# A change to a kernel

A Trainium2 kernel in raw Bass. Each change is traced through the code before it is run; then its result is given, and at the end why.

## The inputs

From the reference program:

~~~python
D_MODEL = 1024
BATCH = 1
SEQ = 256
DEPTH = 2
HEAD_DIM = 64
ATTN_HEADS = 8
ATTN_WIDTH = ATTN_HEADS * HEAD_DIM
GLA_HEADS = 4
GLA_DK = 64
GLA_DV = 128
GLA_K_WIDTH = GLA_HEADS * GLA_DK
GLA_V_WIDTH = GLA_HEADS * GLA_DV
GLA_GATE_RANK = 16
GLA_TAU = 16.0
GLA_CHUNK = 64
MIX_WIDTH = ATTN_WIDTH + GLA_V_WIDTH
IN_WIDTH = 3 * ATTN_WIDTH + 2 * GLA_K_WIDTH + 2 * GLA_V_WIDTH + GLA_GATE_RANK
D_FF = -(-8 * D_MODEL // (3 * 256)) * 256
ROPE_THETA = 500000.0
ROPE_DIM = HEAD_DIM // 4
DILATED_PATTERNS = ((128, 1), (512, 4), (2048, 16))
N_PATTERNS = len(DILATED_PATTERNS)
N_KEYS = DILATED_PATTERNS[0][0] // DILATED_PATTERNS[0][1] + 1
Q_BLOCK = 128
RMS_EPS = 1e-6
F32 = jnp.float32
DEPTH_2 = 1
N_HEADS_FOX = 8
N_HEADS_MOBA = 8
FOX_WIDTH = N_HEADS_FOX * HEAD_DIM
MOBA_WIDTH = N_HEADS_MOBA * HEAD_DIM
MIX_WIDTH_2 = FOX_WIDTH + MOBA_WIDTH
IN_WIDTH_2 = 3 * FOX_WIDTH + 3 * MOBA_WIDTH + N_HEADS_FOX
MOBA_BLOCK = 256
MOBA_TOPK = 3
MOBA_Q_CHUNK = 64
TOP_K = 4
def setup_inputs(seed=0):
    out = dict(first_inputs(seed))
    for name, value in second_inputs(seed + 1).items():
        if name != "x":
            out[name + "_2"] = value
    return out
def setup_inputs(seed=0):
    import zlib
    import numpy as np
    out = dict(_drawn_inputs(seed))
    spreads = {}
    factors = {'b_ada_2': 4.525,
     'g_pre_mix_2': 6.004,
     'g_post_mix_2': 5.861,
     'b_forget_2': 8.0,
     'rel_bias_2': 3.91,
     'g_pre_ffn_2': 2.726,
     'g_post_ffn_2': 8.0,
     'b_router_2': 6.478,
     'b_gate_up_2': 8.0,
     'b_down_2': 52.876}
    for name, (base, spread) in spreads.items():
        noise = np.random.default_rng([zlib.crc32(name.encode()), seed]).standard_normal(out[name].shape)
        drawn = base * np.exp(spread * noise) if base else spread * noise
        out[name] = jnp.asarray(drawn.astype(out[name].dtype))
    for name, factor in factors.items():
        out[name] = (out[name] * factor).astype(out[name].dtype)
    return out
~~~

## The kernel

This version passes the check below. Parts that the changes do not touch are left out, as marked.

~~~python
from contextlib import ExitStack
import concourse.bass as bass
import numpy as np
from concourse import mybir
P = 128
S = 256
T = S // P
D = 1024
KD = D // P
L = 2
HD = 64
AH = 8
AW = AH * HD
GH, GDV = 4, 128
GK = GH * HD
GR = 16
TAU = 16.0
F = 2816
FB = F // P
# ... lines 20 to 29 left out
SCALE = HD ** -0.5
# ... lines 31 to 35 left out
BANK = 512
SLOT = 4096
DENSE_SLOTS = 3
RING = 6
IN_CHUNKS, OUT_CHUNKS = 6, 2
GU_CHUNKS = FB // 2
DN_BLOCKS = 3
DN_CHUNKS = -(-FB // DN_BLOCKS)
# ... lines 44 to 67 left out
def constants():
# ... lines 69 to 87 left out
    for t in range(T):
        to = slice(0, P) if t == 0 else slice(P, 3 * P)
# ... lines 90 to 111 left out
    order = part // 2 * NE + e
    c["before_pair"][:] = order[:, None] < order[None, :]
    c["odd"][:, 0] = 2 * LEAD + part % 2
# ... lines 115 to 120 stand in the diff
    ht_act=6, ht_dve=6, gains_ready=1, post_gains=32, gate_weights=48,
    q_proj=1, q_raw=1, q_rot=1, q_ready=1, k_proj=1, k_raw=1, k_rot=1, k_ready=1,
    v_proj=1, v_ready=1, gqk_proj=1, gqk_ready=1, low_proj=1, low_ready=1, z_proj=1, z_step=3,
    decay_sum=1, gv_proj=1, gv_ready=1, gr_proj=1, gr_ready=1,
    scores=AH, logits=AH, probs=AH, probs_t=AH, probs_ready=AH, attended=AH, attn_out=1,
# ... lines 126 to 132 stand in the diff
)
PERG = dict(
    sel_ready=1, selected=1, gathered=2, xt_act=1, xt_dve=1, wt_t=1, wt_ready=1, gu_ready=2, gu_drained=2, clipped=2,
# ... lines 136 to 139 left out
MIX_AT, MIX_TILE = (1, OUT_CHUNKS + 1), (OUT_CHUNKS, OUT_CHUNKS + 1)
DN_TAIL = DN_CHUNKS - 2
DN_AT, DN_TILE = [n + 1 + (n >= DN_TAIL) for n in range(DN_CHUNKS)], (DN_TAIL + 1, DN_CHUNKS + 1)
PRE_MIX, ATTN, GLA, POST_MIX, PRE_FFN, POST_FFN = range(6)
IN_ORDER_2 = (0, 1, 2, 3, 5, 4)
USED_2 = [("q_proj", L, 1), ("k_proj", L, 1), ("v_proj", L, 1), ("q_proj", L, 2), ("v_proj", L, 2)]
# ... lines 146 to 152 stand in the diff
def times(ap, axis, n):
    return ap.unsqueeze(axis).broadcast_to(tuple(ap.shape[:axis]) + (n,) + tuple(ap.shape[axis:]))
def program(nc, A, const, out):
    ctx = ExitStack()
    with ctx:
# ... lines 158 to 167 left out
        HT = sb("HT", [P, KD, S])
        ring = sb("ring", [P, RING, SLOT])
        K = sb("K", [P, NCONST])
        arena = sb("arena", [P, FB * S])
        gla = sb("gla", [P, 7 * 1024])
# ... lines 173 to 179 left out
        LOW = sb("LOW", [GR, S])
# ... lines 181 to 187 left out
        PA, PB, PC, PD = (pb(n) for n in ("PA", "PB", "PC", "PD"))
        def k_(name, rows=P):
# ... lines 190 to 193 left out
        QRAW, KRAW = (ar(1024 * n, 1024).rearrange("p (b s) -> p b s", s=S) for n in (0, 1))
        QT = ar(2048, 1024).rearrange("p (b s) -> p b s", s=S)
        KT = ar(3072, 2048).rearrange("p (h s) -> p h s", s=S)
        gl = lambda a, n: gla[:, a:a + n]
        V = [ar(5120, AW), gl(6656, AW)]
        GKT = gl(0, 1024).rearrange("p (h s) -> p h s", s=S)
        GQ, GB, DIFF, EDEC = (gl(1024 + 512 * n, 512).rearrange("p (a s) -> p a s", a=2) for n in range(4))
        LA = EDEC
        QE = gl(3072, 1024).rearrange("p (u a s) -> p u a s", u=2, a=2)
        KE = ring[:, 5, 1024:3072].rearrange("p (u h s) -> p u h s", u=2, s=S)
        GV, GRS = (gl(4096 + 1024 * n, 1024).rearrange("p (t n) -> p t n", t=T) for n in (0, 1))
        MERGED = ring[:, 5, 0:T * GH * P].rearrange("p (t h n) -> p t h n", t=T, h=GH)
        ACROSS = gl(6144, 512).rearrange("p (h n) -> p h n", h=GH)
# ... lines 207 to 212 stand in the diff
        ASUM = ring[:, 5, 0:3 * D]
        JUNK = [gl(FB * S, D), prob[:, :, :].rearrange("p a n -> p (a n)")[:, 0:D]]
        MINMAX, SUM, RSUM = (soft[:, n, :] for n in range(3))
        QF, KF, VF = (ar(0, 1024).rearrange("p (b s) -> p b s", s=S), ar(1024, 2048).rearrange("p (h s) -> p h s", s=S),
                      [ar(3072 + AW * t, AW) for t in range(T)])
        r5 = lambda a, n: ring[:, 5, a:a + n]
        GATES = [r5(3 * D, D), r5(2 * D, D)]
        QB, KB, VB = (r5(0, 1024).rearrange("p (b s) -> p b s", s=S), r5(1024, 2048).rearrange("p (h s) -> p h s", s=S),
                      [r5(3072 + AW * t, AW) for t in range(T)])
        BIAS_B = gl(0, AH * 3 * P).rearrange("p (h n) -> p h n", h=AH)
        BIAS_F = gl(AH * 3 * P, AH * 3 * P).rearrange("p (h n) -> p h n", h=AH)
# ... lines 224 to 262 left out
        S_ = {}
# ... lines 264 to 280 left out
        wfull = [sem(f"weights_loaded_{s}") for s in range(DENSE_SLOTS)]
# ... lines 282 to 286 left out
        def upto(name, l, k):
            return S_[name], l * PER[name] + k
# ... lines 289 to 292 left out
            return (eng.value_load(items[0:1, LISTED:LISTED + 1], min_val=1, max_val=MIXED),
                    eng.value_load(items[0:1, LISTED + 1:LISTED + 2], min_val=0, max_val=SAME))
# ... lines 295 to 304 stand in the diff
            return stat[:, row, 8 * ev + a:8 * ev + b]
        def of_head(blocks, r):
            return blocks[r * HD:(r + 1) * HD].rearrange("p (a r) s -> p a r s", r=2)[:, :, r, :]
        def attention(h):
            n = h % AH
            q, k, val, bias, pair = (QF, KF, VF, BIAS_F, PC) if h < AH else (QB, KB, VB, BIAS_B, PB)
            return q[:, n // 2, :], k[:, n, :], [x[:, n * HD:(n + 1) * HD] for x in val], bias[:, n, :], pair
        block = ctx.enter_context(nc.Block())
# ... lines 313 to 319 stand in the diff
                return [(w(name)[:, :, n * S:(n + 1) * S], h * KD * S, KD, S)
                        for h, name in enumerate(("w_gate", "w_up"))]
            else:
                n = DN_BLOCKS * (i - IN_CHUNKS - OUT_CHUNKS - GU_CHUNKS)
                rows, width = min(DN_BLOCKS, FB - n), D
                src = w("w_down")[:, n:n + rows, :]
                if rows == 1:
                    return [(src[:, :, h * BANK:(h + 1) * BANK], h * BANK, 1, BANK) for h in range(2)]
            h = rows // 2
            return [(src[:, 0:h, :], 0, h, width), (src[:, h:rows, :], h * width, rows - h, width)]
        @block.sync
        def _(sp):
            sp.dma_start(X[:, :, :], A["x"][0].rearrange("(t p) d -> p t d", p=P)).then_inc(x_loaded, 16)
            with sp.Fori(0, L) as l:
                for i in range(CHUNKS):
                    s = i % DENSE_SLOTS
                    if i >= DENSE_SLOTS:
                        sp.wait_ge(*upto(USED[i - DENSE_SLOTS][0], l, USED[i - DENSE_SLOTS][1]))
                    else:
                        sp.wait_ge(*upto("dn_done", l, DN_AT[DN_CHUNKS - DENSE_SLOTS + i]))
# ... lines 340 to 342 left out
            for i in range(IN_CHUNKS + OUT_CHUNKS):
                s = i % DENSE_SLOTS
                if i >= DENSE_SLOTS:
                    sp.wait_ge(*upto(*USED_2[i - DENSE_SLOTS]))
                else:
                    sp.wait_ge(*upto("dn_done", L, DN_AT[DN_CHUNKS - DENSE_SLOTS + i]))
                name, n = ("w_in_2", IN_ORDER_2[i]) if i < IN_CHUNKS else ("w_out_2", i - IN_CHUNKS)
                src = A[name][0].rearrange("(c p) n -> p c n", p=P)[:, :, n * BANK:(n + 1) * BANK]
                for h in range(2):
                    rows = slice(h * KD // 2, (h + 1) * KD // 2)
# ... lines 353 to 364 left out
            def load_slot(n, src, wait):
                sp.wait_ge(*wait)
                s, rows = EXPERT_SLOT[n % RING], src.shape[1]
# ... lines 368 to 404 left out
        def _(pool):
# ... lines 406 to 425 left out
            with pool.Fori(0, L) as l:
# ... lines 427 to 434 left out
                nc.gpsimd.memset(ring[:, 5, 0:3072], 0.0).then_inc(S_["zeros_set"], 1)
                row = lambda name: A[name][bass.ds(l, 1), :]
                pool.dma_start(WLOW[:, :, :], A["w_in"][bass.ds(l, 1), :, IN_CHUNKS * BANK:]
                               .rearrange("l (c p) n -> p (l c) n", p=P)).then_inc(S_["gate_weights"], 16)
                pool.dma_start(WGU[:, :], A["gla_w_gate_up"][bass.ds(l, 1), :, :].rearrange("l r n -> (l r) n")) \
                    .then_inc(S_["gate_weights"], 16)
                pool.dma_start(BGATE[:, :], row("gla_b_gate").rearrange("l (a p) -> p (l a)", p=P),
                               allow_slow_non_contiguous=True) \
                    .then_inc(S_["gate_weights"], 16)
# ... lines 444 to 449 stand in the diff
                    for r in range(2):
                        last = nc.gpsimd.tensor_tensor(of_head(KE[:, n % 2], r), of_head(GKT, r),
                                                       EDEC[r * HD:(r + 1) * HD], ALU.mult)
# ... lines 453 to 466 left out
            for n in range(2):
                pool.dma_start(ADAROWS[:, n * D:(n + 1) * D], A["b_ada_2"][0:1, (3 * n + 2) * D:(3 * n + 3) * D]
                               .broadcast_to((P, D))).then_inc(ada_rows_loaded, 16)
            pool.dma_start(POSTG[:, 0, :], A["g_post_mix_2"].broadcast_to((P, D))).then_inc(gates_loaded, 16)
            pool.dma_start(POSTG[:, 1, :], A["g_post_ffn_2"].broadcast_to((P, D))).then_inc(gates_loaded, 16)
# ... lines 472 to 490 left out
        def _(act):
# ... lines 492 to 510 left out
            def square(src, t, ev, done):
                A_(JUNK[t], src, ACT.Square, scale=D ** -0.5, accum_out=st(0, ev, t, t + 1)).then_inc(S_[done], 1)
# ... lines 513 to 519 left out
            def fill_ht(l, n):
                for half in range(2):
# ... lines 522 to 526 left out
                    for b in range(2):
                        c, src = 4 * half + b, (PA, PB)[half][:, 0, b * S:(b + 1) * S]
                        if l is not L:
                            last = A_((HTC if n == 2 else HT)[:, c, :], src, ACT.Copy, scale=GC[:, n * KD + c:n * KD + c + 1])
                        elif n == 1:
                            last = A_(HT[:, c, :], src, ACT.Copy)
                        else:
                            last = A_(HT[:, c, :], src, ACT.Identity, scale=cols[:, n, c:c + 1], bias=cols[:, n + 1, c:c + 1])
                    last.then_inc(S_["ht_act"], 1)
# ... lines 536 to 542 stand in the diff
                act.wait_ge(*upto("hidden_t", l, i + 1))
                A_(ACTC[:, 2 * i:2 * i + 2, :].rearrange("p f s -> p (f s)"), PB[:, i % 2, :], ACT.Copy) \
                    .then_inc(S_["hidden_coarse"], 1)
            def softmax_exp(h, e, at):
                for t in range(T):
                    part = e[:, 0:P] if t == 0 else e[:, P:3 * P]
                    last = A_(part, part, ACT.Exp, scale=-1.0, bias=MINMAX[:, at + t * AH:at + t * AH + 1],
                              accum_out=SUM[:, at + t * AH:at + t * AH + 1])
                last.then_inc(S_["probs"], 1)
            def decay(l, n):
                act.wait_ge(*upto("gla_diff", l, n + 1))
                A_(DIFF[:, :, :], DIFF[:, :, :], ACT.Abs).then_inc(S_["gla_abs"], 1)
                act.wait_ge(*upto("gla_abs", l, n + 1))
                if n:
                    act.wait_ge(*upto("gla_qe", l, n))
                    act.wait_ge(*upto("gla_ke", l, n))
                A_(EDEC[:, :, :], DIFF[:, :, :], ACT.Exp, scale=-1.0 / TAU).then_inc(S_["gla_decay"], 1)
            act.wait_ge(x_loaded, 16)
            for t in range(T):
# ... lines 562 to 581 stand in the diff
                    last = A_(DIFF[:, a, :], PA[:, 1, a * S:(a + 1) * S], ACT.Abs, bias=BGATE[:, a:a + 1])
                last.then_inc(S_["z_step"], 1)
                act.wait_ge(*upto("z_step", l, 1))
# ... lines 585 to 595 stand in the diff
                    if h + 1 < LEVELS:
                        decay(l, h + 1)
                    act.wait_ge(*upto("probs_t", l, h + 1))
                    if h >= 2:
                        act.wait_ge(*upto("attended", l, h - 1))
                    A_(prob[:, 2 + h % 2, :], PA[:, h % 2, 0:3 * P], ACT.Copy).then_inc(S_["probs_ready"], 1)
                act.wait_ge(*upto("attn_out", l, 1))
                for t in range(T):
                    last = A_(ar(AW * t, AW), XN[:, t, 0:AW], ACT.Square, scale=AW ** -0.5, accum_out=st(0, ATTN, t, t + 1))
                last.then_inc(S_["sq_attn"], 1)
# ... lines 606 to 615 stand in the diff
                    act.wait_ge(*upto("gu_done", l, i + 1))
                    if i:
                        act.wait_ge(*upto("act_done", l, i))
# ... lines 619 to 627 stand in the diff
                A_(modc[:, bass.ds(l, 1), :], PC[:, 0:1, 0:2 * KD], ACT.Copy).then_inc(S_["ada_cols"], 1)
            fill_ht(L, 0)
            def take(pair, done, n, q, k, val, zeros):
                if q is not None:
                    act.wait_ge(*upto("q_proj", L, n))
                    A_(q.rearrange("p b s -> p (b s)"), banks(pair), ACT.Copy, scale=-SCALE).then_inc(S_["q_ready"], 1)
                elif k is not None:
                    act.wait_ge(*upto("k_proj", L, n))
# ... lines 636 to 638 left out
                    last.then_inc(S_["k_ready"], 1)
                else:
                    act.wait_ge(*upto("v_proj", L, n))
                    for t in range(T):
                        last = A_(val[t], pair[:, t, :], ACT.Copy)
                    last.then_inc(S_["v_ready"], 1)
            def take_flipped(n):
                act.wait_ge(flipped_done, n + 1)
                act.wait_ge(gates_biased, 1)
                A_(BIAS_B.rearrange("p h n -> p (h n)")[:, n * D:(n + 1) * D], banks(PD), ACT.Copy).then_inc(bias_b_ready, 1)
# ... lines 649 to 652 left out
            A_(LF[:, 1], LF[:, 1], ACT.Exp, scale=-1.0).then_inc(forget_step, 1)
# ... lines 654 to 656 left out
            A_(DIST, PD[0:AH, 0, :], ACT.Copy).then_inc(dist_copied, 1)
# ... lines 658 to 666 left out
            for h in range(2 * AH):
# ... lines 668 to 672 left out
                A_(prob[:, 2 + h % 2, :], PA[:, h % 2, 0:3 * P], ACT.Copy).then_inc(S_["probs_ready"], 1)
# ... lines 674 to 681 left out
            A_(PARTED.rearrange("p u s -> p (u s)"), PA[:, 1, :], ACT.Copy).then_inc(parted, 1)
# ... lines 683 to 690 left out
            with act.Fori(0, mixed + same) as G:
                act.wait_ge(*pair_("wt_t", G, 1))
                A_(WT, PA[:, 0, 0:S], ACT.Copy).then_inc(S_["wt_ready"], 1)
                for x in range(2):
                    act.wait_ge(*pair_("clipped", G, x + 1))
                    A_(SIG, XG, ACT.Sigmoid, scale=ALPHA).then_inc(S_["sig_ready"], 1)
# ... lines 697 to 702 left out
                A_(YP[:, 0:BANK], PB[:, 0, :], ACT.Copy).then_inc(S_["yp_act"], 1)
            norms(L, 1, [pair_("combined", mixed + same, 0)] * T, POST_FFN, None)
        @block.vector
        def _(dve):
# ... lines 707 to 712 left out
            def normed(l, n, ev, t):
                dve.wait_ge(*upto("rstd_pre", l, T * n + t + 1))
                v.tensor_scalar(XN[:, t, :], X[:, t, :], st(2, ev, t, t + 1), None, ALU.mult).then_inc(S_["pre_ready"], 1)
# ... lines 716 to 726 left out
            def fill_ht(l, n):
                for half in range(2):
# ... lines 729 to 731 left out
                    for b in range(2):
# ... lines 733 to 738 left out
                        else:
                            last = v.tensor_scalar(HT[:, c, :], src, cols[:, n, c:c + 1], cols[:, n + 1, c:c + 1],
                                                   ALU.mult, ALU.add)
                    last.then_inc(S_["ht_dve"], 1)
            def fill_fine(l):
                dve.wait_ge(*upto("ht_dve", l, 6))
                dve.wait_ge(*upto("ht_act", l, 6))
                for c in range(KD):
                    pair, b = (PA, c) if c < KD // 2 else (PB, c - KD // 2)
# ... lines 748 to 753 stand in the diff
                v.tensor_tensor(rest, w, rounding, ALU.subtract).then_inc(S_["w_fine"], 1)
            def modulation(l, some):
                for s in some:
# ... lines 757 to 759 left out
                    if kc == 0:
                        ins = v.tensor_scalar(acc, w, cc[:, 1, kc:kc + 1], None, ALU.mult)
# ... lines 762 to 765 left out
            def hidden_fine(l, i):
                dve.wait_ge(*upto("hidden_coarse", l, i + 1))
                two = slice(2 * i, 2 * i + 2)
                v.tensor_tensor(ACTF[:, two, :].rearrange("p f s -> p (f s)"), PB[:, i % 2, :], ACTC[:, two, :].rearrange("p f s -> p (f s)"),
                                ALU.subtract).then_inc(S_["hidden_fine"], 1)
            def rope(l, raw, rot, cos, sin, tmp, add, ready):
                dve.wait_ge(const_loaded, 16)
                dve.wait_ge(*upto(ready[0] + "_raw", l, 1))
                v.tensor_tensor(tmp, raw, times(k_(cos), 1, 4), ALU.mult).then_inc(S_["dve_step"], 1)
                steps[0] += 1
                dve.wait_ge(*upto(ready[0] + "_rot", l, 1))
                dve.wait_ge(*upto("dve_step", l, steps[0]))
                then(l, v.tensor_tensor(raw, banks(rot).rearrange("p (b s) -> p b s", s=S), times(k_(sin), 1, 4),
                                        ALU.mult))
                add().then_inc(S_[ready], 1)
            def add_q():
                return v.tensor_tensor(QT, QT, QRAW, ALU.add)
            def add_k():
                for r in range(2):
                    rows = slice(r * HD, (r + 1) * HD)
# ... lines 786 to 799 left out
            def attended(l, at, pair, to):
                then(l, v.reciprocal(RSUM[:, at:at + T * AH], SUM[:, at:at + T * AH]))
                for t in range(T):
                    last = v.tensor_tensor(XN[:, t, to:to + AW].rearrange("p (h d) -> p h d", d=HD),
                                           pair[:, t, :].rearrange("p (h d) -> p h d", d=HD),
                                           times(RSUM[:, at + t * AH:at + (t + 1) * AH], 2, HD), ALU.mult)
                return last
            def difference(l, n):
                b = 2 << n
                view = GB.rearrange("p a s -> p (a s)").rearrange("p (m b) -> p m b", b=b)
                if n:
                    dve.wait_ge(*upto("gla_decay", l, n))
# ... lines 812 to 817 stand in the diff
                if n == LEVELS - 1:
                    last = v.tensor_copy(ACROSS, PB[:, 0, :].rearrange("p (h n) -> p h n", h=GH))
                else:
                    m = k_("level")[:, (n % LEVELS) * P:(n % LEVELS + 1) * P].bitcast(U32)
                    for t in range(T):
                        last = v.copy_predicated(MERGED[:, t], times(m, 1, GH),
                                                 PB[:, t, :].rearrange("p (h n) -> p h n", h=GH))
# ... lines 825 to 829 left out
                normed(0, 0, PRE_MIX, t)
            dve.wait_ge(ones_set, 1)
# ... lines 832 to 843 stand in the diff
                    last = v.tensor_scalar(LA[:, a, :], PA[:, 1, a * S:(a + 1) * S], BGATE[:, a:a + 1], 0.0,
                                           ALU.add, ALU.min)
                then(l, last)
                dve.wait_ge(*upto("z_step", l, 3))
                then(l, v.tensor_tensor(LA, LA, DIFF, ALU.subtract))
                for a in range(2):
                    last = v.tensor_tensor_scan(GB[:, a, :], ones[:, 0:1].broadcast_to((P, S)),
                                                LA[:, a, :], 0.0, ALU.mult, ALU.add)
# ... lines 852 to 865 stand in the diff
                        merge(l, n - 1)
                merge(l, LEVELS - 1)
                dve.wait_ge(*upto("attended", l, AH))
                attended(l, 0, PC, 0).then_inc(S_["attn_out"], 1)
# ... lines 870 to 873 left out
                for t in range(T):
                    last = v.tensor_tensor(XN[:, t, AW:D], PD[:, t, :], GRS[:, t, :], ALU.mult)
                dve.wait_ge(*upto("rstd_attn", l, 1))
                dve.wait_ge(*upto("attn_out", l, 1))
                for t in range(T):
                    last = v.tensor_scalar(XN[:, t, 0:AW], XN[:, t, 0:AW], st(2, ATTN, t, t + 1), None, ALU.mult)
                then(l, last)
                dve.wait_ge(*upto("rstd_gla", l, 1))
                for t in range(T):
                    w = XN[:, t, AW:D].rearrange("p (h n) -> p h n", n=GDV)
# ... lines 884 to 894 stand in the diff
                    if i >= 2:
                        dve.wait_ge(*upto("hidden_t", l, i - 1))
# ... lines 897 to 907 stand in the diff
                residual(l, 1, POST_FFN, PRE_MIX)
                assert steps[0] == PER["dve_step"], steps
# ... lines 910 to 938 left out
            v.tensor_tensor(LF[:, 0], LF[:, 0], LF[:, 1], ALU.subtract).then_inc(log_forget, 1)
            dve.wait_ge(forget_sums, 1)
            v.tensor_copy(LF[:, 2], PB[:, 0, 0:T * AH].rearrange("p (t h) -> p t h", t=T)).then_inc(forget_cum, 1)
# ... lines 942 to 960 left out
            attended(L, T * AH, PB, AW).then_inc(S_["mixed_ready"], 1)
# ... lines 962 to 1028 left out
            v.tensor_copy(items[0:1, 0:LISTED], PB[0:1, 0, 4:4 + LISTED]).then_inc(items_ready, 1)
# ... lines 1030 to 1048 left out
            with dve.Fori(0, mixed + same) as G:
                for x in range(2):
# ... lines 1051 to 1054 left out
                    v.scalar_tensor_tensor(XL, XL, 1.0, XG, ALU.add, ALU.mult).then_inc(S_["gated"], 1)
# ... lines 1056 to 1059 left out
                    v.tensor_tensor(ACTV, XL, SIG, ALU.mult).then_inc(S_["actv_ready"], 1)
# ... lines 1061 to 1066 left out
                v.tensor_copy(YP[:, BANK:D], PB[:, 1, :]).then_inc(S_["yp_dve"], 1)
            residual(L, 1, POST_FFN, None)
        @block.tensor
        def _(pe):
# ... lines 1071 to 1074 left out
            def transposes(l, n):
                for t in range(T):
# ... lines 1077 to 1080 left out
                    for c in range(KD):
                        pair, b = (PA, c) if c < KD // 2 else (PB, c - KD // 2)
# ... lines 1083 to 1087 left out
            def ht_ready(l, n, c):
                if c % 4 == 0:
                    pe.wait_ge(*upto("ht_act", l, 2 * n + c // 4 + 1))
                    pe.wait_ge(*upto("ht_dve", l, 2 * n + c // 4 + 1))
            def project_t(l, i, pair, done):
                w = weights(l, i)
                w = w.rearrange("p (c n) -> p c n", n=BANK)
                for b in range(4):
                    for c in range(KD):
                        if i == 0 and b == 0:
                            ht_ready(l, 0, c)
                        last = mm(pair[:, b // 2, (b % 2) * S:(b % 2 + 1) * S], w[:, c, b * P:(b + 1) * P],
                                  HT[:, c, :], start=c == 0, stop=c == KD - 1)
                last.then_inc(S_[done], 1)
            def project(l, i, pair, done):
                w = weights(l, i)
                w = w.rearrange("p (c n) -> p c n", n=BANK)
                for t in range(T):
                    for c in range(KD):
# ... lines 1107 to 1112 stand in the diff
                    w = weights(l, IN_CHUNKS + n).rearrange("p (c n) -> p c n", n=BANK)
                    for t in range(T):
                        for c in range(KD):
                            if n + t == 0:
                                ht_ready(l, 1, c)
                            last = mm((PC, PD)[t][:, n, :], HT[:, c, t * P:(t + 1) * P], w[:, c, :], start=c == 0,
                                      stop=c == KD - 1)
                        if t == T - 1 or n == OUT_CHUNKS - 1:
                            last.then_inc(S_["mix_done"], 1)
            def transpose_hidden(l, i):
# ... lines 1123 to 1129 left out
                last.then_inc(S_["hidden_t"], 1)
            def rotate(l, raw, pair, done):
                for b in range(2):
                    last = mm(pair[:, b, :], k_("rotate"), raw[:, 2 * b:2 * b + 2, :].rearrange("p b s -> p (b s)"),
                              start=True, stop=True)
                last.then_inc(S_[done], 1)
            def score(l, h, q=None, k=None):
                if h >= 2:
                    pe.wait_ge(*upto("logits", l, h - 1))
                q, k = (QT[:, h // 2, :], KT[:, h, :]) if q is None else (q, k)
                for t in range(T):
                    part = slice(0, P) if t == 0 else slice(P, 3 * P)
                    last = mm(PD[:, h % 2, part], q[:, t * P:(t + 1) * P], k[:, 0:(t + 1) * P],
                              start=True, stop=True)
                last.then_inc(S_["scores"], 1)
# ... lines 1145 to 1151 left out
            def attend(l, h, val=None, pair=PC):
                pe.wait_ge(*upto("probs_ready", l, h + 1))
                pt = prob[:, 2 + h % 2, :]
                to = slice(h % AH * HD, (h % AH + 1) * HD)
# ... lines 1156 to 1158 left out
                mm(pair[:, 1, to], pt[:, 2 * P:3 * P], val[1], start=False, stop=True).then_inc(S_["attended"], 1)
            def level(l, n):
                if n >= 0:
                    pe.wait_ge(*upto("gla_qe", l, n + 1))
# ... lines 1163 to 1165 left out
                for h in range(GH):
# ... lines 1167 to 1169 left out
                    for t in range(T):
                        cols = slice(t * P, (t + 1) * P)
                        last = mm(PB[:, t, h * P:(h + 1) * P], k[:, h, cols], q[:, h // 2, cols], start=True, stop=True)
                last.then_inc(S_["gla_scores"], 1)
# ... lines 1174 to 1177 left out
            pe.wait_ge(ones_set, 1)
            with pe.Fori(0, L) as l:
# ... lines 1180 to 1209 stand in the diff
                for h in range(AH):
                    if h + 1 < AH:
                        score(l, h + 1)
# ... lines 1213 to 1218 left out
                for h in range(GH):
                    cols = slice(h * P, (h + 1) * P)
                    mm(PD[:, 0, cols], MERGED[:, 0, h, :], GV[:, 0, cols], start=True, stop=True)
                    mm(PD[:, 1, cols], ACROSS[:, h, :], GV[:, 0, cols], start=True, stop=False)
                    last = mm(PD[:, 1, cols], MERGED[:, 1, h, :], GV[:, 1, cols], start=False, stop=True)
                last.then_inc(S_["gla_done"], 1)
# ... lines 1225 to 1232 stand in the diff
                        acc = (PD, PA)[i % 2][:, t, :].rearrange("p (u n) -> p u n", u=2)
                        rows = slice(t * P, (t + 1) * P)
                        for c in range(KD):
                            if i + t == 0:
                                ht_ready(l, 2, c)
# ... lines 1238 to 1244 stand in the diff
                    if i:
                        transpose_hidden(l, i - 1)
                tail, one, both = DN_BLOCKS * DN_TAIL, ((0,), (1,)), range(T)
                for tiles, blocks in (*((t, range(DN_BLOCKS)) for t in one), (both, range(DN_BLOCKS, tail)),
                                      *((t, range(tail, FB)) for t in one)):
                    if tiles == (1,) and blocks[0] == 0:
                        transpose_hidden(l, GU_CHUNKS - 1)
                    for f in blocks:
                        if f % 2 == 0 and tiles != (1,):
                            pe.wait_ge(*upto("hidden_fine", l, f // 2 + 1))
                        if f == FB - 2 and tiles == (0,):
                            pe.wait_ge(*upto("ada_used", l, ADA_STEPS))
                            for n in range(2):
                                last = mm(PA[:, n, :], ones[:, :], ASUM[:, 2 * D + n * BANK:2 * D + (n + 1) * BANK],
# ... lines 1259 to 1267 stand in the diff
                                acc, at = (PC, PD)[t][:, n, :], slice(n * BANK, (n + 1) * BANK)
                                mm(acc, ACTC[:, f, rows], wc[:, at], start=f == 0, stop=False)
                                mm(acc, ACTC[:, f, rows], wf[:, at], start=False, stop=False)
                                last = mm(acc, ACTF[:, f, rows], wc[:, at], start=False, stop=f == FB - 1)
                        if f == FB - 1 or f % DN_BLOCKS == DN_BLOCKS - 1 and tiles != (0,):
                            last.then_inc(S_["dn_done"], 1)
                pe.wait_ge(*upto("x_ready", l, T + 1))
                for n in range(2 * KD):
                    last = mm(PC[:, 0, n:n + 1], ASUM[:, n * P:(n + 1) * P], ones[:, 0:1], start=True, stop=True)
# ... lines 1277 to 1299 left out
            mm(PD[0:AH, 0, :], REL[:, :], k_("bucket", BUCKETS + 1), start=True, stop=True).then_inc(dist_done, 1)
# ... lines 1301 to 1306 left out
            mm(PB[:, 0, AH:2 * AH], upto_, lf[:, 1, :], start=False, stop=True).then_inc(forget_sums, 1)
            pe.wait_ge(*upto("q_ready", L, 1))
            project(L, 2, PC, "v_proj")
            flip(1)
            pe.wait_ge(*upto("k_ready", L, 1))
            project_t(L, 3, PA, "q_proj")
            flip(2)
            pe.wait_ge(*upto("v_ready", L, 1))
# ... lines 1315 to 1325 left out
            pe.wait_ge(*upto("q_ready", L, 2))
            project_t(L, 5, PA, "k_proj")
            pe.wait_ge(bias_f, 2)
            for h in range(2 * AH):
                if h == 0:
                    score(L, 0, *attention(0)[0:2])
                    pe.wait_ge(*upto("v_ready", L, 2))
                    pe.wait_ge(*upto("k_ready", L, 2))
# ... lines 1334 to 1358 left out
            mm(PB[:, 0, 2:4], ones[:, :], FLAGS, start=True, stop=True).then_inc(places_done, 1)
# ... lines 1360 to 1370 left out
            mm(PB[0:1, 0, 4:4 + LISTED], k_("expert"), PERM, start=True, stop=True).then_inc(items_done, 1)
# ... lines 1372 to 1477 left out
~~~

## The check

Each version is built for the chip and then run in the instruction-level simulator with its race detector on. The run must end, and the outputs must be finite and agree with the reference within bounds. A version can fail by a data race, a semaphore race, a deadlock, NaN or inf, wrong values, a read of memory that it has not written, or a refusal by the build. The simulator fills memory that was never written with NaN and refuses most reads of bytes that still belong to an earlier tile. The race detector takes semaphore waits and drains, with what follows from them, as order. Queue order serves between TensorE's matmuls and transposes, except in the row-tile case below; on another engine it does not order a compute instruction's write after an earlier compute instruction's read, whatever the distance. It also counts as data races, when nothing orders them, two engines on one PSUM bank and 32-partition quadrant, reads included; two matmuls from different row tiles of one tiling mode into one bank and quadrant; and two Pool instructions in which different Q7 cores both read or both write the same 16 partitions, the cores being counted from each operand's start partition. A wait on an engine's compute instruction covers its earlier compute instructions. Most reads of SBUF or PSUM bytes last written under another tensor's name are refused, padding included.

## Change 1, to the kernel above

~~~diff
--- before.py
+++ after.py
@@ -115,6 +115,8 @@
     c["expert"][:, 0] = e
     c["pairs"][:] = np.arange(MIXED) * 2
     return np.concatenate([c[k] for k in CONST], axis=1).astype(np.float32)
+IN_ORDER = (0, 2, 1, 4, 3, 5)
+IN_SPLIT = (1, 3, 5)
 PER = dict(
     x_ready=2 * T, sq_post=2 * T, sq_pre=2 * T, rstd_post=2 * T, rstd_pre=2 * T, pre_ready=2 * T,
     sq_attn=1, sq_gla=1, rstd_attn=1, rstd_gla=1, mixed_ready=1, transposed_a=3, transposed_b=3,
@@ -126,7 +128,7 @@
     gla_diff=LEVELS, gla_abs=LEVELS, gla_decay=LEVELS, gla_qe=LEVELS, gla_ke=LEVELS,
     gla_scores=LEVELS + 1, gla_merged=LEVELS + 1, gla_done=1, gla_square=1, zeros_set=1,
     mix_done=OUT_CHUNKS + 1, dn_done=DN_CHUNKS + 1, gu_done=GU_CHUNKS, silu_done=GU_CHUNKS, act_done=GU_CHUNKS,
-    ht_fine=1, w_coarse=GU_CHUNKS + DN_CHUNKS, w_fine=GU_CHUNKS + DN_CHUNKS, hidden_t=GU_CHUNKS,
+    ht_coarse=1, ht_fine=2, w_coarse=len(IN_SPLIT) + GU_CHUNKS + DN_CHUNKS, w_fine=len(IN_SPLIT) + GU_CHUNKS + DN_CHUNKS, hidden_t=GU_CHUNKS,
     hidden_coarse=GU_CHUNKS, hidden_fine=GU_CHUNKS,
     c_silu=1, ada_used=ADA_STEPS, ada_mod=2, ada_rows=1, ada_cols=1,
     dve_step=12, pool_step=2 + 4 * T,
@@ -146,7 +148,7 @@
 FREED_2 = [("k_proj", L, 2), ("k_proj", L, 2), ("k_proj", L, 2), ("attended", L, 2 * AH),
            ("mix_done", L, MIX_AT[0]), ("mix_done", L, MIX_AT[1])]
 EXPERT_SLOT = [3, 4, 2, 5, 0, 1]
-USED = ([(n, 1) for n in ("q_proj", "k_proj", "v_proj", "gqk_proj", "gv_proj", "gr_proj")]
+USED = ([(n, 1) for n in ("q_proj", "v_proj", "k_proj", "gv_proj", "gqk_proj", "gr_proj")]
         + [("mix_done", n) for n in MIX_AT] + [("gu_done", n + 1) for n in range(GU_CHUNKS)]
         + [("dn_done", PER["dn_done"] + n) for n in DN_AT])
 GAINS = (("mix_pre_norm", 0, KD), ("attn_out_norm", KD, 4), ("gla_out_norm", KD + 4, 4), ("ffn_pre_norm", 2 * KD, KD))
@@ -207,6 +209,8 @@
         HTC, HTF = (rounded(n, [P, KD, S]) for n in ("HT", "XN"))
         ACTC, ACTF = (rounded(n, [P, FB, S]) for n in ("arena", "gla"))
         ring_r = rounded("ring", [P, RING, SLOT])
+        INC = ring_r[:, DENSE_SLOTS + 1, 0:KD * S].rearrange("p (c s) -> p c s", s=S)
+        INF = HTF[:, :, :]
         SG = gl(FB * S, 2 * P * T).rearrange("p (t n) -> p t n", t=T)
         HID = gl(FB * S + 2 * P * T, 4 * P * T).rearrange("p (u t n) -> p u t n", u=2, t=T)
         ADAB = prob[:, :, :].rearrange("p a n -> p (a n)").rearrange("p (u n) -> p u n", u=ADA_BUFFERS)
@@ -295,10 +299,14 @@
         def chunk_loaded(l, i):
             return wfull[i % DENSE_SLOTS], l * (32 * USES) + 32 * (i // DENSE_SLOTS + 1)
         def split(k):
-            i = IN_CHUNKS + OUT_CHUNKS + k
-            width = SLOT if k < GU_CHUNKS else min(DN_BLOCKS, FB - DN_BLOCKS * (k - GU_CHUNKS)) * D
-            return (i, ring[:, i % DENSE_SLOTS, 0:width], ring_r[:, i % DENSE_SLOTS, 0:width],
-                    ring_r[:, DENSE_SLOTS + k % 2, 0:width])
+            if k < len(IN_SPLIT):
+                i, width, to = IN_SPLIT[k], SLOT, DENSE_SLOTS
+            else:
+                n = k - len(IN_SPLIT)
+                i, to = IN_CHUNKS + OUT_CHUNKS + n, DENSE_SLOTS + n % 2
+                width = SLOT if n < GU_CHUNKS else min(DN_BLOCKS, FB - DN_BLOCKS * (n - GU_CHUNKS)) * D
+            return i, ring[:, i % DENSE_SLOTS, 0:width], ring_r[:, i % DENSE_SLOTS, 0:width], ring_r[:, to, 0:width]
+        GU, DN = len(IN_SPLIT), len(IN_SPLIT) + GU_CHUNKS
         def banks(pair):
             return pair[:, :, :].rearrange("p a n -> p (a n)")
         def st(row, ev, a, b):
@@ -313,7 +321,7 @@
         def layer_chunk(l, i):
             w = lambda name: A[name][bass.ds(l, 1), :, :].rearrange("l (c p) n -> p (l c) n", p=P)
             if i < IN_CHUNKS + OUT_CHUNKS:
-                name, n = ("w_in", i) if i < IN_CHUNKS else ("w_out", i - IN_CHUNKS)
+                name, n = ("w_in", IN_ORDER[i]) if i < IN_CHUNKS else ("w_out", i - IN_CHUNKS)
                 src, rows, width = w(name)[:, :, n * BANK:(n + 1) * BANK], KD, BANK
             elif i < IN_CHUNKS + OUT_CHUNKS + GU_CHUNKS:
                 n = i - IN_CHUNKS - OUT_CHUNKS
@@ -444,6 +452,8 @@
                 pool.dma_start(POSTG[:, 0, :], row("mix_post_norm").broadcast_to((P, D))).then_inc(S_["post_gains"], 16)
                 pool.dma_start(POSTG[:, 1, :], row("ffn_post_norm").broadcast_to((P, D))).then_inc(S_["post_gains"], 16)
                 for n in range(LEVELS):
+                    if n == 0:
+                        pool.wait_ge(*upto("gqk_ready", l, 1))
                     pool.wait_ge(*upto("gla_decay", l, n + 1))
                     if n >= 2:
                         pool.wait_ge(*upto("gla_scores", l, n))
@@ -536,7 +546,7 @@
             def coarse(l, k):
                 i, w, _, to = split(k)
                 act.wait_ge(*chunk_loaded(l, i))
-                if k >= 2:
+                if i > IN_SPLIT[0] and not GU <= k < GU + 2:
                     act.wait_ge(*upto(USED[i - 2][0], l, USED[i - 2][1]))
                 A_(to, w, ACT.Copy).then_inc(S_["w_coarse"], 1)
             def hidden_coarse(l, i):
@@ -562,20 +572,21 @@
                 square(X[:, t, :], t, PRE_MIX, "sq_pre")
             with act.Fori(0, L) as l:
                 fill_ht(l, 0)
+                act.wait_ge(*upto("ht_act", l, 2))
+                act.wait_ge(*upto("ht_dve", l, 2))
+                A_(INC, HT[:, :, :], ACT.Copy).then_inc(S_["ht_coarse"], 1)
+                coarse(l, 0)
                 act.wait_ge(*upto("q_proj", l, 1))
                 A_(QRAW.rearrange("p b s -> p (b s)"), banks(PC), ACT.Copy).then_inc(S_["q_raw"], 1)
+                act.wait_ge(*upto("v_proj", l, 1))
+                for t in range(T):
+                    last = A_(V[t], PD[:, t, :], ACT.Copy)
+                last.then_inc(S_["v_ready"], 1)
+                coarse(l, 1)
                 act.wait_ge(*upto("k_proj", l, 1))
                 A_(KRAW.rearrange("p b s -> p (b s)"), banks(PA), ACT.Copy).then_inc(S_["k_raw"], 1)
-                act.wait_ge(*upto("v_proj", l, 1))
-                for t in range(T):
-                    last = A_(V[t], PC[:, t, :], ACT.Copy)
-                last.then_inc(S_["v_ready"], 1)
-                act.wait_ge(*upto("gqk_proj", l, 1))
-                A_(GQ.rearrange("p a s -> p (a s)"), PD[:, 0, :], ACT.Copy, scale=SCALE)
-                act.wait_ge(*upto("zeros_set", l, 1))
-                for r in range(2):
-                    last = A_(of_head(GKT, r), PD[r * HD:(r + 1) * HD, 1, :].rearrange("p (a s) -> p a s", s=S), ACT.Copy)
-                last.then_inc(S_["gqk_ready"], 1)
+                act.wait_ge(*upto("gv_proj", l, 1))
+                A_(GV, PC[:, :, :], ACT.Copy).then_inc(S_["gv_ready"], 1)
                 act.wait_ge(*upto("z_proj", l, 1))
                 act.wait_ge(*upto("gate_weights", l, 48))
                 for a in range(2):
@@ -585,11 +596,16 @@
                 A_(DIFF[:, :, :], DIFF[:, :, :], ACT.Exp, scale=-1.0).then_inc(S_["z_step"], 1)
                 act.wait_ge(*upto("z_step", l, 2))
                 A_(DIFF[:, :, :], DIFF[:, :, :], ACT.Ln, bias=1.0).then_inc(S_["z_step"], 1)
-                act.wait_ge(*upto("gv_proj", l, 1))
-                A_(GV, PB[:, :, :], ACT.Copy).then_inc(S_["gv_ready"], 1)
+                coarse(l, 2)
+                decay(l, 0)
+                act.wait_ge(*upto("gqk_proj", l, 1))
+                A_(GQ.rearrange("p a s -> p (a s)"), PB[:, 0, :], ACT.Copy, scale=SCALE)
+                act.wait_ge(*upto("zeros_set", l, 1))
+                for r in range(2):
+                    last = A_(of_head(GKT, r), PB[r * HD:(r + 1) * HD, 1, :].rearrange("p (a s) -> p a s", s=S), ACT.Copy)
+                last.then_inc(S_["gqk_ready"], 1)
                 act.wait_ge(*upto("gr_proj", l, 1))
                 A_(GRS, PC[:, :, :], ACT.Silu).then_inc(S_["gr_ready"], 1)
-                decay(l, 0)
                 for h in range(AH):
                     act.wait_ge(*upto("logits", l, h + 1))
                     softmax_exp(h, prob[:, h % 2, :], h)
@@ -606,10 +622,10 @@
                 act.wait_ge(*upto("gla_done", l, 1))
                 A_(ar(1024, 1024), banks(PD), ACT.Square, scale=GDV ** -0.5).then_inc(S_["gla_square"], 1)
                 fill_ht(l, 1)
-                coarse(l, 0)
+                coarse(l, GU)
                 norms(l, 0, [upto("mix_done", l, n) for n in MIX_TILE], POST_MIX, PRE_FFN)
                 fill_ht(l, 2)
-                coarse(l, 1)
+                coarse(l, GU + 1)
                 act.wait_ge(c_loaded, 16)
                 A_(cc[:, 1, :], cc[:, 0, :], ACT.Silu).then_inc(S_["c_silu"], 1)
                 for i in range(GU_CHUNKS):
@@ -619,9 +635,9 @@
                     A_(SG, (PD, PA)[i % 2][:, :, 0:S], ACT.Silu).then_inc(S_["silu_done"], 1)
                     if i:
                         hidden_coarse(l, i - 1)
-                    coarse(l, i + 2)
+                    coarse(l, GU + i + 2)
                 hidden_coarse(l, GU_CHUNKS - 1)
-                for k in range(GU_CHUNKS + 2, GU_CHUNKS + DN_CHUNKS):
+                for k in range(DN + 2, DN + DN_CHUNKS):
                     coarse(l, k)
                 norms(l, 1, [upto("dn_done", l, PER["dn_done"] + n) for n in DN_TILE], POST_FFN, PRE_MIX)
                 act.wait_ge(*upto("ada_mod", l, 2))
@@ -748,6 +764,9 @@
                     last = v.scalar_tensor_tensor(HTF[:, c, :], pair[:, b // 2, (b % 2) * S:(b % 2 + 1) * S],
                                                   GC[:, 2 * KD + c:2 * KD + c + 1], HTC[:, c, :], ALU.mult, ALU.subtract)
                 last.then_inc(S_["ht_fine"], 1)
+            def rows_fine(l):
+                dve.wait_ge(*upto("ht_coarse", l, 1))
+                v.tensor_tensor(INF, HT[:, :, :], INC, ALU.subtract).then_inc(S_["ht_fine"], 1)
             def fine(l, k):
                 _, w, rest, rounding = split(k)
                 dve.wait_ge(*upto("w_coarse", l, k + 1))
@@ -812,6 +831,13 @@
                 v.tensor_tensor(DIFF.rearrange("p a s -> p (a s)").rearrange("p (m b) -> p m b", b=b), view,
                                 view[:, :, b // 2 - 1:b // 2].broadcast_to(tuple(view.shape)), ALU.subtract) \
                     .then_inc(S_["gla_diff"], 1)
+            def scaled_q(l, n):
+                dve.wait_ge(*upto("gla_decay", l, n + 1))
+                if n == 0:
+                    dve.wait_ge(*upto("gqk_ready", l, 1))
+                if n >= 2:
+                    dve.wait_ge(*upto("gla_scores", l, n))
+                v.tensor_tensor(QE[:, n % 2], GQ, EDEC, ALU.mult).then_inc(S_["gla_qe"], 1)
             def merge(l, n):
                 dve.wait_ge(*upto("gla_scores", l, n + 2))
                 v.memset(wait_col[:, 2:3], 0.0)
@@ -832,12 +858,15 @@
             with dve.Fori(0, L) as l:
                 steps[0] = 0
                 fill_ht(l, 0)
-                rope(l, QRAW, PD, "cos_q", "sin_q", QT, add_q, "q_ready")
+                rows_fine(l)
+                fine(l, 0)
+                rope(l, QRAW, PB, "cos_q", "sin_q", QT, add_q, "q_ready")
+                fine(l, 1)
+                dve.wait_ge(*upto("low_proj", l, 1))
+                v.tensor_copy(LOW[:, :], PA[0:GR, 0, 0:S]).then_inc(S_["low_ready"], 1)
                 dve.wait_ge(*upto("q_ready", l, 1))
                 dve.wait_ge(*upto("zeros_set", l, 1))
-                rope(l, KRAW, PB, "cos_k", "sin_k", QRAW, add_k, "k_ready")
-                dve.wait_ge(*upto("low_proj", l, 1))
-                v.tensor_copy(LOW[:, :], PA[0:GR, 0, 0:S]).then_inc(S_["low_ready"], 1)
+                rope(l, KRAW, PD, "cos_k", "sin_k", QRAW, add_k, "k_ready")
                 dve.wait_ge(*upto("z_step", l, 1))
                 dve.wait_ge(*upto("gate_weights", l, 48))
                 for a in range(2):
@@ -852,14 +881,14 @@
                 last.then_inc(S_["decay_sum"], 1)
                 dve.wait_ge(*upto("decay_sum", l, 1))
                 difference(l, 0)
+                fine(l, 2)
+                scaled_q(l, 0)
                 merge(l, -1)
                 for h in range(AH):
                     logits(l, h, k_("dilated"), h)
                     n = h
-                    dve.wait_ge(*upto("gla_decay", l, n + 1))
-                    if n >= 2:
-                        dve.wait_ge(*upto("gla_scores", l, n))
-                    v.tensor_tensor(QE[:, n % 2], GQ, EDEC, ALU.mult).then_inc(S_["gla_qe"], 1)
+                    if n:
+                        scaled_q(l, n)
                     if n + 1 < LEVELS:
                         difference(l, n + 1)
                     if n:
@@ -884,11 +913,11 @@
                     last = v.tensor_tensor(w, w, times(st(2, GLA, t * GH, (t + 1) * GH), 2, GDV), ALU.mult)
                 last.then_inc(S_["mixed_ready"], 1)
                 fill_ht(l, 1)
-                fine(l, 0)
+                fine(l, GU)
                 residual(l, 0, POST_MIX, PRE_FFN)
                 fill_ht(l, 2)
                 fill_fine(l)
-                fine(l, 1)
+                fine(l, GU + 1)
                 dve.wait_ge(*upto("c_silu", l, 1))
                 for i in range(GU_CHUNKS):
                     dve.wait_ge(*upto("silu_done", l, i + 1))
@@ -897,11 +926,11 @@
                     v.tensor_tensor(HID[:, i % 2], SG, (PD, PA)[i % 2][:, :, S:2 * S], ALU.mult).then_inc(S_["act_done"], 1)
                     if i:
                         hidden_fine(l, i - 1)
-                    fine(l, i + 2)
+                    fine(l, GU + i + 2)
                     modulation(l, range(ADA_STEPS)[ADA_BUFFERS * i:ADA_BUFFERS * (i + 1)])
                 hidden_fine(l, GU_CHUNKS - 1)
                 for i in range(GU_CHUNKS, GU_CHUNKS + DN_CHUNKS - 2):
-                    fine(l, i + 2)
+                    fine(l, GU + i + 2)
                     modulation(l, range(ADA_STEPS)[ADA_BUFFERS * i:ADA_BUFFERS * (i + 1)])
                 dve.wait_ge(*upto("ada_mod", l, 1))
                 v.tensor_copy(ring[:, 5, bass.ds(3 * D - l * D, D)], banks(PA)).then_inc(S_["ada_rows"], 1)
@@ -1107,6 +1136,18 @@
                         last = mm(pair[:, t, :], HT[:, c, t * P:(t + 1) * P], w[:, c, :], start=c == 0,
                                   stop=c == KD - 1)
                 last.then_inc(S_[done], 1)
+            def project_split(l, k, pair, done):
+                pe.wait_ge(*upto("w_fine", l, k + 1))
+                if k == 0:
+                    pe.wait_ge(*upto("ht_fine", l, 1))
+                wf, wc = (w.rearrange("p (c n) -> p c n", n=BANK) for w in split(k)[2:])
+                for t in range(T):
+                    rows = slice(t * P, (t + 1) * P)
+                    for c in range(KD):
+                        mm(pair[:, t, :], INC[:, c, rows], wc[:, c, :], start=c == 0, stop=False)
+                        mm(pair[:, t, :], INC[:, c, rows], wf[:, c, :], start=False, stop=False)
+                        last = mm(pair[:, t, :], INF[:, c, rows], wc[:, c, :], start=False, stop=c == KD - 1)
+                last.then_inc(S_[done], 1)
             def project_out(l):
                 transposes(l, 1)
                 for n in range(OUT_CHUNKS):
@@ -1180,30 +1221,30 @@
                 transposes(l, 0)
                 pe.wait_ge(*upto("ada_cols", l, 1))
                 project_t(l, 0, PC, "q_proj")
-                project_t(l, 1, PA, "k_proj")
+                project_split(l, 0, PD, "v_proj")
                 pe.wait_ge(const_loaded, 16)
                 pe.wait_ge(*upto("q_raw", l, 1))
-                rotate(l, QRAW, PD, "q_rot")
-                project(l, 2, PC, "v_proj")
+                rotate(l, QRAW, PB, "q_rot")
+                project_t(l, 2, PA, "k_proj")
+                project_split(l, 1, PC, "gv_proj")
+                pe.wait_ge(*upto("gate_weights", l, 48))
                 pe.wait_ge(*upto("k_raw", l, 1))
-                rotate(l, KRAW, PB, "k_rot")
-                pe.wait_ge(*upto("q_ready", l, 1))
-                project_t(l, 3, PD, "gqk_proj")
-                pe.wait_ge(*upto("gate_weights", l, 48))
                 for c in range(KD):
                     last = mm(PA[0:GR, 0, 0:S], WLOW[:, c, :], HT[:, c, :], start=c == 0, stop=c == KD - 1)
                 last.then_inc(S_["low_proj"], 1)
-                pe.wait_ge(*upto("k_ready", l, 1))
-                project(l, 4, PB, "gv_proj")
+                pe.wait_ge(*upto("v_ready", l, 1))
+                rotate(l, KRAW, PD, "k_rot")
                 pe.wait_ge(*upto("low_ready", l, 1))
                 for a in range(2):
                     last = mm(PA[:, 1, a * S:(a + 1) * S], WGU[:, a * P:(a + 1) * P], LOW[:, :], start=True, stop=True)
                 last.then_inc(S_["z_proj"], 1)
-                pe.wait_ge(*upto("v_ready", l, 1))
-                project(l, 5, PC, "gr_proj")
+                pe.wait_ge(*upto("q_ready", l, 1))
+                project_t(l, 4, PB, "gqk_proj")
+                pe.wait_ge(*upto("gv_ready", l, 1))
+                project_split(l, 2, PC, "gr_proj")
+                pe.wait_ge(*upto("k_ready", l, 1))
+                score(l, 0)
                 pe.wait_ge(*upto("gqk_ready", l, 1))
-                score(l, 0)
-                pe.wait_ge(*upto("gv_ready", l, 1))
                 level(l, -1)
                 pe.wait_ge(*upto("decay_sum", l, 1))
                 pe.wait_ge(*upto("gr_ready", l, 1))
@@ -1225,8 +1266,8 @@
                 project_out(l)
                 transposes(l, 2)
                 for i in range(GU_CHUNKS):
-                    pe.wait_ge(*upto("w_fine", l, i + 1))
-                    wf, wc = (w.rearrange("p (u c n) -> p c u n", u=2, c=KD) for w in split(i)[2:])
+                    pe.wait_ge(*upto("w_fine", l, GU + i + 1))
+                    wf, wc = (w.rearrange("p (u c n) -> p c u n", u=2, c=KD) for w in split(GU + i)[2:])
                     if i >= 2:
                         pe.wait_ge(*upto("act_done", l, i - 1))
                     for t in range(T):
@@ -1238,7 +1279,7 @@
                             mm(acc, HTC[:, c, rows], wc[:, c], start=c == 0, stop=False)
                             mm(acc, HTC[:, c, rows], wf[:, c], start=False, stop=False)
                         if i + t == 0:
-                            pe.wait_ge(*upto("ht_fine", l, 1))
+                            pe.wait_ge(*upto("ht_fine", l, 2))
                         for c in range(KD):
                             last = mm(acc, HTF[:, c, rows], wc[:, c], start=False, stop=c == KD - 1)
                     last.then_inc(S_["gu_done"], 1)
@@ -1259,9 +1300,9 @@
                                           start=True, stop=True)
                             last.then_inc(S_["ada_mod"], 1)
                         if f % DN_BLOCKS == 0 and tiles != (1,):
-                            pe.wait_ge(*upto("w_fine", l, GU_CHUNKS + f // DN_BLOCKS + 1))
+                            pe.wait_ge(*upto("w_fine", l, DN + f // DN_BLOCKS + 1))
                         wf, wc = (w.rearrange("p (f n) -> p f n", n=D)[:, f % DN_BLOCKS]
-                                  for w in split(GU_CHUNKS + f // DN_BLOCKS)[2:])
+                                  for w in split(DN + f // DN_BLOCKS)[2:])
                         for t in tiles:
                             rows = slice(t * P, (t + 1) * P)
                             for n in range(2):
~~~

### Trace

1. The hunks in order.
- `IN_ORDER`, `IN_SPLIT` are new. `ht_coarse=1`, `ht_fine=2`, `w_coarse` and `w_fine` become 3+11+8=22 per layer.
- `USED` is reordered to q, v, k, gv, gqk, gr.
- `INC` is 2048 columns of ring slot 4; `INF` is the rounded view of XN.
- `split` gets three leading entries, all rounding into slot 3; `GU`=3, `DN`=14. `layer_chunk` reads `IN_ORDER[i]`.
- Pool waits for `gqk_ready` before the first KE.
- ScalarE: new `coarse` condition, INC copy, three coarse calls, V from PD, GV from PC, GQ/GKT from PB, earlier `decay(l, 0)`.
- VectorE: `rows_fine`, `scaled_q`, three fine calls; q rotation read from PB, k rotation from PD.
- TensorE: `project_split`, new projection order and banks; GU/DN offsets; `ht_fine` wait 2.

2. Chunks. The columns loaded are 0,2,1,4,3,5: q, v, k, gv, gqk, gr. Calls are `project_t(l, 0)` q, split 0 (i=1) v, `project_t(l, 2)` k, split 1 (i=3) gv, `project_t(l, 4)` gqk, split 2 (i=5) gr. `USED` lists the same. The loader for chunk 4 (slot 1) waits for `v_proj`; for chunk 8 (slot 2), `gr_proj`. Each slot is freed by its own reader.

3. Is slot 3 overwritten too soon, being single-buffered? For k=1, i=3, `coarse` waits for `USED[1]`, `v_proj`, the reader of split 0. For k=2, i=5, it waits for `USED[3]`, `gv_proj`. Those projections wait for `w_fine`, so VectorE's reads of the rounding are covered too. For k=0 no wait stands; the earlier reader is the down projection of the last layer (n=18 in slot 3, n=17 in slot 4), and ScalarE's closing `norms` waits through `DN_TILE`=(7,9), the ninth and last `dn_done`. k=GU and GU+1 skip the wait; ScalarE has by then met `gr_proj` for GRS, after every read of slot 3 and INC. For k=GU+2, i=10, `USED[8]` is `gu_done` 1, the reader of n=0. Last, k=21: i=26, `USED[24]`, two chunks back in the same slot.

4. INC and INF. ScalarE waits for `ht_act` 2 and `ht_dve` 2, so both halves of HT are written by both engines before `A_(INC, HT[:, :, :], ACT.Copy)`. `rows_fine` waits for `ht_coarse`, which carries VectorE's own HT writes back to it. Does INF overwrite XN while TensorE still transposes it? HT's halves come from the PA and PB transposes of both tiles; fill_ht's own wait lines are left out, but its source is that PSUM and the finished halves stand behind the transposes. TensorE reads INF last in `gr_proj`; the next XN write is `attended`, behind `dve.wait_ge(*upto("attended", l, AH))`, whose matmuls come later in the same queue. HT is rewritten in `fill_ht(l, 1)` after `mixed_ready`, far behind these reads.

5. Names and dtypes: INC, wc and wf are written through `ring_r`, INF through `HTF`, and the matmuls read the same views. `fine` works in place on chunk slots 1, 0, 2, after the load that `coarse` waited for; no plain projection reads a split chunk. Sizes: INC `[P, 8, 256]`, stationary 128 columns, moving 512, one bank. Each bank gets 24 matmuls, start on the first only, stop on the last. By the Trainium skill's PSUM page the first clears the bank's bits and the rest add, and here each bank holds one group.

6. Counts. `ht_fine`: `rows_fine` gives l*2+1, `fill_fine` l*2+2; the gate-up wait is 2. `w_fine`: k+1 for k=0..2, GU+i+1 up to 14, then DN+7+1=22. VectorE's loops run GU+2+i for i=0..18: fine(GU), fine(GU+1), then up to i+2=18, k=21. ScalarE's last is DN+7=21. All match 22.

7. PSUM pairs on TensorE. q in PC after `ada_cols`. v in PD: the old PD readers are last layer's norms and residual; `w_fine` 1 follows both. q rotation in PB: `ht_ready` at c=4 has passed both fill_ht readers. k in PA likewise at c=0. gv in PC after `q_raw`. Low projection in PA after `k_raw`. k rotation in PD after `v_ready`. z in PA bank 1 after `low_ready`. gqk in PB after `q_ready`, which ends the rope read of PB. gr in PC after `gv_ready`. score(0) in PD after `k_ready`. level(-1) in PB after `gqk_ready`. attend in PC comes behind `gr_ready`, probability transposes in PA behind `decay_sum`. PA bank 1 is read by ScalarE, then by VectorE only after `z_step` 1. The skill counts a collision by bank and quadrant, reads included; no pair here lacks a wait.

8. Could the new order wait in a circle? `v_proj` needs fine 0, which needs coarse 0, which needs only HT and chunk 1. `gv_proj` needs fine 1, behind rope q; rope needs `q_raw` and `q_rot`, both earlier. Coarse 1 needs chunk 3, freed by `q_proj`. `z_proj` needs the LOW copy after fine 1. difference(0) follows z, then fine 2 needs coarse 2, which needs chunk 5 (freed by `k_proj`) and `gv_proj`. `decay(l, 0)` needs `gla_diff` 1, issued before fine 2. gqk needs chunk 4 (freed by `v_proj`) and `q_ready`; `gr_proj` needs `w_fine` 3, whose chain does not include gqk. `scaled_q(l, 0)` needs decay and `gqk_ready`; merge(-1) needs level(-1), which needs neither. No cycle.

9. Moved waits. Formerly `gla_decay` followed `gqk_ready` on ScalarE, so KE and QE got GKT and GQ through it. Decay now comes first; is GKT or GQ read early? Pool has `pool.wait_ge(*upto("gqk_ready", l, 1))` for n=0, and `scaled_q` has the same for n=0. Both orders persist for later n.

10. EDEC is LA: `decay(l, 0)` writes it after `gla_diff` 1, which follows the scan through `decay_sum`. decay 1 waits for `gla_qe` 1 and `gla_ke` 1. QE buffers alternate with the `gla_scores` wait for n>=2 kept. difference(1) waits `gla_decay` 1 before rewriting DIFF.

11. Moved writes. V[1] at gla 6656:7168 lies over HID, whose transposes ended before last layer's `dn_done`. GV 4096:5120 and V[0] lie over ACTF and ACTC, also ended. GKT still waits for `zeros_set`; K rope still waits for `q_ready` (QRAW as scratch) and `zeros_set`. What lines 427–434 clear is not shown.

12. Values: three terms drop only the product of two residuals, the same scheme as the gate-up and down projections, now on v, gv and gr. Later routing could be sensitive, but the omitted term is small.

13. The forecast is a pass. The riskiest new access is the repeated rounding into slot 3 beside INC in slot 4; `USED[i - 2]` and ScalarE's `gr_proj` wait close it. What remains is the unseen lines, possible name clashes and numeric margin.

Verdict before the run: it passes the check (chance of passing: 80 in 100).

### Result

The version passed the check.

## Why change 1 passed

A near version failed with a data race:

~~~text
RaceCondition: Single-core race (core 0)
WRITE(gla) without proper synchronization with prior op READ(gla) which is Pool instruction #25, but this WRITE is only synchronized with Pool instructions through #19.
Prior Instruction I-1045 :  PL TensorTensor wait:S[gla_decay]>=R[Pool_tmp_1042] out=[dt.float32@ring_set+21504:[[24576, 64], [512, 2], [1, 256]]] in=[dt.float32@gla_set:[[7168, 64], [512, 2], [1, 256]], dt.float32@gla_set+2560:[[7168, 64], [1, 512]]] op=AluOpType.mult 
[cut]
~~~

From that version to this one:

~~~diff
--- before.py
+++ after.py
@@ -453,4 +453,6 @@
                 pool.dma_start(POSTG[:, 1, :], row("ffn_post_norm").broadcast_to((P, D))).then_inc(S_["post_gains"], 16)
                 for n in range(LEVELS):
+                    if n == 0:
+                        pool.wait_ge(*upto("gqk_ready", l, 1))
                     pool.wait_ge(*upto("gla_decay", l, n + 1))
                     if n >= 2:
~~~

The change moves `decay(l, 0)` ahead of the ScalarE copies that fill GQ and GKT. Before, the first `gla_decay` increment came after `gqk_ready` on ScalarE, so Pool's wait for decay also covered GKT. Afterwards it says nothing about GKT. The order now rests on the added lines `if n == 0:` and `pool.wait_ge(*upto("gqk_ready", l, 1))`.

The near version lacks exactly those lines. Its message names a Pool TensorTensor that waits only on `gla_decay`. It reads `gla_set`, where GKT starts, and `gla_set+2560`, which is EDEC (1024 + 3 × 512), and writes `ring_set+21504`, which is 5 × 4096 + 1024, the start of KE buffer 0. The later WRITE(gla) is ordered with Pool only through instruction #19, while the reader is #25. The cut message does not name the writer; likely it is `last = A_(of_head(GKT, r), PB[...], ACT.Copy)`, which waits for `gqk_proj` and `zeros_set` but not for this Pool read.

The rule, from the message and the stated check: a write after another engine's read needs a semaphore order. With the wait, GKT is complete before Pool's first KE multiply. VectorE's GQ read is held likewise by the `gqk_ready` wait in `scaled_q`.

On a chip. No chip run of this version is shown, and a pass in the simulator leaves that open.

The trace in hindsight. The forecast was right. Step 9 decided it: it saw that decay no longer follows the GKT write and quoted Pool's new wait. It asked only about reading early; the near run reported the same missing order from the writer's side.

Step 6 is false in "for i=0..18": the loops cover `range(GU_CHUNKS)` and then up to `GU_CHUNKS + DN_CHUNKS - 3`, so i = 0..16. The last call is GU + 18 = 21, and the count of 22 stands.

Step 8 is false in "level(-1), which needs neither": TensorE issues `pe.wait_ge(*upto("gqk_ready", l, 1))` directly before it. No circle follows.

Step 13 named slot 3 reuse as riskiest; the near run shows that GKT's order also hung on a single wait. Steps 4 and 11 leaned on left-out lines. The pass settles step 12's numeric doubt for the tested inputs.

To carry over. When a producer is moved earlier on its engine, list the buffers whose readiness its semaphore used to imply, and check that each consumer on another engine now waits for those buffers' own semaphore or for one that still implies it.
